# A change to a kernel

A Trainium2 kernel in Tile for eight cores. Each change is traced through the code before it is run; then its result is given, and at the end why.

## The inputs

From the reference program:

~~~python
D_MODEL = 1024
BATCH = 1
SEQ = 1024
DEPTH = 1
CHUNK = 64
EPS = 1e-6
RWKV_HEAD = 64
RWKV_HEADS = 8
RWKV_WIDTH = RWKV_HEADS * RWKV_HEAD
DECAY_LORA = 64
ICLR_LORA = 64
GATE_LORA = 128
GN_EPS = 64e-5
MLSTM_HEADS = 4
MLSTM_DK = 64
MLSTM_DV = 128
MLSTM_QK = MLSTM_HEADS * MLSTM_DK
MLSTM_WIDTH = MLSTM_HEADS * MLSTM_DV
CONV_WIDTH = 4
GATE_SOFTCAP = 15.0
MIX_WIDTH = RWKV_WIDTH + MLSTM_WIDTH
RWKV_COLS = 3 * RWKV_WIDTH + DECAY_LORA + ICLR_LORA + GATE_LORA
MLSTM_COLS = 2 * MLSTM_QK + 2 * MLSTM_WIDTH + 2 * MLSTM_HEADS
IN_COLS = RWKV_COLS + MLSTM_COLS
N_GROUPS = 4
EXPERTS_PER_GROUP = 8
N_EXPERTS = N_GROUPS * EXPERTS_PER_GROUP
TOP_K = 2
D_EXPERT = 256
kernel_name = 'hybrid_rwkv7_mlstm_hmoe_block'
~~~

The reference program's inputs, by name, type and shape, before any split over the cores:

~~~text
x: bfloat16 [1, 1024, 1024]
c: bfloat16 [1, 1024]
ada_w: bfloat16 [1, 1024, 6144]
ada_b: bfloat16 [1, 6144]
mix_norm_w: bfloat16 [1, 1024]
w_in: bfloat16 [1, 1024, 3336]
rwkv_mu: bfloat16 [1, 1792]
rwkv_w0: bfloat16 [1, 512]
rwkv_w_up: bfloat16 [1, 64, 512]
rwkv_a0: bfloat16 [1, 512]
rwkv_a_up: bfloat16 [1, 64, 512]
rwkv_g_up: bfloat16 [1, 128, 512]
rwkv_k_k: bfloat16 [1, 512]
rwkv_k_a: bfloat16 [1, 512]
rwkv_r_k: bfloat16 [1, 8, 64]
rwkv_gn_w: bfloat16 [1, 512]
rwkv_gn_b: bfloat16 [1, 512]
mlstm_conv_w: bfloat16 [1, 4, 512]
mlstm_conv_b: bfloat16 [1, 512]
mlstm_i_b: bfloat16 [1, 4]
mlstm_f_b: bfloat16 [1, 4]
mlstm_hn_w: bfloat16 [1, 512]
w_out: bfloat16 [1, 1024, 1024]
ffn_norm_w: bfloat16 [1, 1024]
moe_w_group: bfloat16 [1, 1024, 4]
moe_b_group: bfloat16 [1, 4]
moe_w_router: bfloat16 [1, 1024, 32]
moe_b_router: bfloat16 [1, 32]
moe_w_gate: bfloat16 [1, 32, 1024, 256]
moe_w_up: bfloat16 [1, 32, 1024, 256]
moe_w_down: bfloat16 [1, 32, 256, 1024]
final_norm_w: bfloat16 [1024]
~~~

## The kernel

This version passes the check below. Parts that the changes do not touch are left out, as marked.

~~~python
import concourse.bass as bass
from concourse import mybir
F32 = mybir.dt.float32
BF = mybir.dt.bfloat16
I32 = mybir.dt.uint32
FH = mybir.dt.float16
ALU = mybir.AluOpType
AF = mybir.ActivationFunctionType
AX = mybir.AxisListType
ALL = ("core_a", "core_b", "hbm")
GROUPS = [list(range(8))]
DECAY_C = 0.6065306597126334
# ... lines 13 to 32 left out
def exchange(tc, out_ap, in_ap, stream=None, **kw):
    with tc.collective(replica_groups=GROUPS, shared_outs=[out_ap],
                       shared_ins=[in_ap] if "reduce" in kw else [], sems=1, stream=stream) as cc:
        (recv,) = cc.sems
        inc = cc.remote_dma_broadcast_einops(out_ap, in_ap, remote_sem=recv, **kw)
        cc.wait_inc(recv, inc, acquire=[out_ap],
                    acquire_for_writing=[in_ap] if "reduce" in kw else [])
def kernel(tc, ins, outs):
    nc = tc.nc
    out = outs[0]
    pid = nc.partition_id()
    hid = pid // 2
    V, A, G, T, SP = nc.vector, nc.scalar, nc.gpsimd, nc.tensor, nc.sync
# ... lines 46 to 49 left out
    with tc.sbuf_pool(name="const", bufs=1) as cp, tc.sbuf_pool(name="mid", bufs=1) as mp, \
            tc.psum_pool(name="ps", bufs=8) as pp, \
            tc.tile_pool(name="dram", bufs=1, space=bass.MemoryType.DRAM) as dp:
        def ps(dt=F32, n=512):
            return pp.tile([128, n], dt, name="psb", tag="psb")
        def ct(shape, dt=F32, name=None, pool=cp):
            return pool.tile(shape, dt, name=name, tag=name)
        ms = tc.manual_schedule(engines={mybir.EngineType.PE, mybir.EngineType.DVE, mybir.EngineType.Activation})
        ms.__enter__()
        sA = tc.sbuf_pool(name="stA", bufs=1, side="right")
        ap_ = sA.__enter__()
        sE = tc.sbuf_pool(name="stE", bufs=1)
        ae_ = sE.__enter__()
        warm = ct([1, 2], F32, "warm")
        V.memset(warm[:], 0.0)
        A.activation(out=warm[:, 1:2], in_=warm[:, 0:1], func=AF.Tanh)
        rows = lambda ap: ap.rearrange("(j p) -> j p", p=128)
        prC = ct([8, 128], BF, "prC")
        SP.dma_start(out=prC[:], in_=rows(ins["c"][0, :]))
        adaw = ct([128, 8, 768], BF, "adaw", ae_)
        adaw_v = ins["ada_w"][0].rearrange("(j p) c -> p j c", p=128)
        for q in range(2):
# ... lines 72 to 85 stand in the diff
            SP.dma_start(out=prow[3 + i:4 + i, 0:64], in_=ins[n][0].unsqueeze(0))
        SP.dma_start(out=prow[7:8, 0:64], in_=ins["rwkv_r_k"][0])
        for i, n in enumerate(("rwkv_gn_w", "rwkv_gn_b", "mlstm_hn_w")):
            SP.dma_start(out=prow[8 + i:9 + i, 0:64], in_=ins[n][0].unsqueeze(0))
        SP.dma_start(out=prow[11:13, :], in_=rows(ins["rwkv_mu"][0, 1536:1792]))
        SP.dma_start(out=prow[13:17, :].rearrange("k (h c) -> k h c", h=2),
                    in_=ins["mlstm_conv_w"][0].rearrange("k (h c) -> k h c", h=2)[:, :, bass.ds(hid * 64, 64)])
        SP.dma_start(out=prow[17:18, :].rearrange("k (h c) -> k h c", h=2),
                    in_=ins["mlstm_conv_b"][0:1, :].rearrange("k (h c) -> k h c", h=2)[:, :, bass.ds(hid * 64, 64)])
        ifb_b = ct([8, 2], BF, "ifb_b")
        SP.dma_start(out=ifb_b[:, 0:1], in_=ins["mlstm_i_b"][0, bass.ds(hid, 1)].unsqueeze(0).to_broadcast([8, 1]))
        SP.dma_start(out=ifb_b[:, 1:2], in_=ins["mlstm_f_b"][0, bass.ds(hid, 1)].unsqueeze(0).to_broadcast([8, 1]))
        wa_b = ct([128, 64], BF, "wa_b")
        SP.dma_start(out=wa_b[0:64, :], in_=ins["rwkv_w_up"][0])
# ... lines 100 to 111 stand in the diff
        G.affine_select(out=ident[:], in_=ident[:], pattern=[[-1, 128]], compare_op=ALU.not_equal,
                        fill=1.0, base=0, channel_multiplier=1)
        identb = ct([128, 128], BF, "identb")
        V.tensor_copy(out=identb[:], in_=ident[:])
        ones = ct([128, 128], F32, "ones")
        V.memset(ones[:], 1.0)
        mhalf = ct([128, 16], F32, "mhalf")
        V.memset(mhalf[:], -0.5)
        bdo = ct([128, 128], F32, "bdo")
        V.memset(bdo[:], 0.0)
        V.memset(bdo[0:64, 0:64], 1.0)
        V.memset(bdo[64:128, 64:128], 1.0)
        mstr = ct([128, 2, 128], F32, "mstr")
        G.affine_select(out=mstr[:, 0, :], in_=bdo[:], pattern=[[1, 128]], compare_op=ALU.is_gt,
                        fill=0.0, base=0, channel_multiplier=-1)
        G.affine_select(out=mstr[:, 1, :], in_=bdo[:], pattern=[[1, 128]], compare_op=ALU.is_ge,
                        fill=0.0, base=0, channel_multiplier=-1)
        mones = ct([128, 128], FH, "mones")
        V.memset(mones[:], -1.0)
        ident16 = ct([128, 128], FH, "ident16")
        V.tensor_copy(out=ident16[:], in_=ident[:])
# ... lines 133 to 155 left out
        for q in range(2):
            V.tensor_copy(out=id64[64 * q:64 * q + 64, :], in_=ident[64 * q:64 * q + 64, 64 * q:64 * q + 64])
# ... lines 158 to 168 left out
        xTo = ct([128, 8, 128], BF, "xTo", ae_)
        xT = ct([128, 8, 1024], BF, "xT", ap_)
        rbo = ct([128, 128], F32, "rbo", ae_)
        rb = ct([128, 1024], F32, "rb", ap_)
        def rstd_of(src, tagp, n, eps, width, mp=None):
            junk = ct([128, 1024], F32, "sqj", mp)
            ss = ct([128, 1], F32, tagp + "ss")
            A.activation(out=junk[:, 0:width], in_=src, func=AF.Square, accum_out=ss[:])
            V.tensor_scalar(out=ss[:], in0=ss[:], scalar1=1.0 / n, scalar2=eps, op0=ALU.mult, op1=ALU.add)
            r = ct([128, 1], F32, tagp + "r")
            G.tensor_tensor(out=r[:], in0=ss[:], in1=mhalf[:, 0:1], op=ALU.pow)
            return r
        def x_T(R):
            pt = pp.tile([128, 1024], BF, name="psb", tag="psb")
            for j in range(8):
                T.transpose(pt[:, 128 * j:128 * j + 128],
                            xt[:, 128 * j:128 * j + 128] if R < 0 else xall[:, R, 128 * j:128 * j + 128], identb[:])
            pv = pt[:, :].rearrange("p (j t) -> p j t", j=8)
            dst = xTo[:] if R < 0 else xT[:, :, 128 * R:128 * R + 128]
            if R % 2 == 0:
# ... lines 189 to 205 stand in the diff
        V.tensor_copy(out=cc[:], in_=pA[:, 0:8])
        sg = ct([128, 8], F32, "sg")
        A.activation(out=sg[:], in_=cc[:], func=AF.Tanh, scale=0.5)
        sc = ct([128, 8], F32, "sc")
        V.tensor_scalar(out=sg[:], in0=sg[:], scalar1=0.5, scalar2=0.5, op0=ALU.mult, op1=ALU.add)
        V.tensor_mul(out=sc[:], in0=sg[:], in1=cc[:])
        def split3(dst, src, tagp):
            V.tensor_copy(out=dst[:, :, 0], in_=src)
            d1 = ct([128, 8], F32, tagp + "d1")
            V.tensor_tensor(out=d1[:], in0=src, in1=dst[:, :, 0], op=ALU.subtract)
            V.tensor_copy(out=dst[:, :, 1], in_=d1[:])
# ... lines 217 to 237 stand in the diff
        wse = wsend[:].rearrange("p (h two) f -> p h two f", two=2)
        V.tensor_copy(out=wsend[:, :, 0:64], in_=v8(0))
        V.tensor_copy(out=wsend[:, :, 64:128], in_=v8(512))
        A.copy(out=wsend[:, :, 128:192], in_=v8(1024))
        A.copy(out=wsend[:, :, 192:256], in_=v8(RW + 1024))
        h4 = lambda c0, n: wrows[:, c0:c0 + 4 * n].rearrange("p (h f) -> p h f", h=4)
        for two in range(2):
            V.tensor_copy(out=wse[:, :, two, 256:320], in_=h4(RW, 64))
            V.tensor_copy(out=wse[:, :, two, 320:384], in_=h4(RW + 256, 64))
            V.tensor_copy(out=wse[:, :, two, 512:514],
                          in_=wrows[:, RW + 1536:RW + 1544].rearrange("p (g h) -> p h g", g=2))
# ... lines 249 to 261 stand in the diff
        aT = ct([128, 2, 8], F32, "aT")
        for i, off in ((0, 8), (1, 32)):
            V.scalar_tensor_tensor(out=aT[:, i, :], in0=modf[:, off:off + 8], scalar=1.0, in1=pcA[:, 8 * i:8 + 8 * i],
                                   op0=ALU.add, op1=ALU.mult)
        sh3 = ct([128, 8, 3], BF, "sh3")
        split3(sh3, modf[:, 0:8], "sh")
        whi = ct([128, 8, 770], BF, "whi", ap_)
        wlo = ct([128, 8, 770], FH, "wlo", ap_)
        def split_w(src, s0, c0, n, js=range(8)):
            for j in js:
                A.activation(out=whi[:, j, c0:c0 + n], in_=src[:, j, s0:s0 + n], func=AF.Copy, scale=aT[:, 0, j:j + 1])
                V.scalar_tensor_tensor(out=wlo[:, j, c0:c0 + n], in0=src[:, j, s0:s0 + n], scalar=aT[:, 0, j:j + 1],
                                       in1=whi[:, j, c0:c0 + n], op0=ALU.mult, op1=ALU.subtract)
        split_w(wl, 0, 514, 256)
        pbB = ps()
        for j in range(8):
            st, sp_ = j == 0, j == 7
            T.matmul(pbB[0:3, 256:512], lhsT=sh3[:, j, :], rhs=wl[:, j, :], start=st, stop=sp_)
        brl = ct([3, 256], F32, "brl", ae_)
        V.tensor_copy(out=brl[:], in_=pbB[0:3, 256:512])
        pbc = ps()
        for i in range(2):
            T.matmul(pbc[:, i:i + 1], lhsT=brl[:, 128 * i:128 * i + 128], rhs=ones[0:3, 0:1], start=True, stop=True)
        lb = ct([128, 2], F32, "lb")
        V.tensor_copy(out=lb[:], in_=pbc[:, 0:2])
        lsend = ct([128, 2, 128], F32, "lsend", ae_)
        for i in range(2):
            p_ = ps()
            for j in range(8):
                for (w_, st, sp_) in ((whi, j == 0, False), (wlo, False, j == 7)):
                    T.matmul(p_[:, 0:128], lhsT=w_[:, j, 514 + 128 * i:642 + 128 * i], rhs=xTo[:, j, :], start=st, stop=sp_)
            V.tensor_tensor(out=lsend[:, i, :], in0=p_[:, 0:128], in1=rbo[:], op=ALU.mult)
            V.tensor_scalar(out=lsend[:, i, :], in0=lsend[:, i, :], scalar1=lb[:, i:i + 1], scalar2=None, op0=ALU.add)
# ... lines 295 to 303 stand in the diff
            pt = ps()
            for q in range(4):
                T.matmul(pt[:, 128 * q:128 * q + 128], lhsT=ones[:], rhs=dg[:, 4 * hh + q, :], start=True, stop=True)
            A.copy(out=rb[:, 512 * hh:512 * hh + 512], in_=pt[:])
        pad = {n: ct([128, 513], F32, "pad" + n, mp) for n in "rkv"}
        oraw = ct([128, 1024], F32, "oraw", mp)
        qraw = ct([128, 1027], F32, "qraw", mp)
        VG = ct([128, 8, 130], F32, "VG", mp)
        def proj(c0, hh):
            p_ = ps()
            for j in range(8):
                for (w_, st, sp_) in ((whi, j == 0, False), (wlo, False, j == 7)):
                    T.matmul(p_[:], lhsT=w_[:, j, c0:c0 + 128], rhs=xT[:, j, 512 * hh:512 * hh + 512], start=st, stop=sp_)
            return p_
        def fold(p_, base, t, hh):
            V.tensor_tensor(out=t[64 * hh:64 * hh + 64, 1:513], in0=p_[base:base + 64, :],
                            in1=rb[base:base + 64, 512 * hh:512 * hh + 512], op=ALU.mult)
        def edge(t, i):
            V.tensor_copy(out=t[0:64, 0:1], in_=nfb[0:64, i:i + 1])
            V.tensor_copy(out=t[64:128, 0:1], in_=t[0:64, 512:513])
        V.tensor_copy(out=prow[0:11, 64:128], in_=prow[0:11, 0:64])
        pP = pp.tile([128, 64], BF, name="psb", tag="psb")
        T.transpose(pP[:, 0:18], prow[:], identb[0:18, 0:18])
        pcol = ct([128, 18], F32, "pcol")
        V.tensor_copy(out=pcol[:], in_=pP[:, 0:18])
        pom = ct([128, 18], F32, "pom")
        V.tensor_scalar(out=pom[:], in0=pcol[:], scalar1=-1.0, scalar2=1.0, op0=ALU.mult, op1=ALU.add)
        col = lambda i: pcol[:, i:i + 1]
        om = lambda i: pom[:, i:i + 1]
        w0, a0, k_k, k_a, r_k, gn_w, gn_b, hn_w = (col(i) for i in range(3, 11))
        cvw = pcol[:, 13:18]
        ph = ct([128, 18], F32, "ph")
        V.tensor_scalar(out=ph[:], in0=pcol[:], scalar1=0.5, scalar2=None, op0=ALU.mult)
        w0h, a0h, kah, hnh = (ph[:, i:i + 1] for i in (3, 4, 6, 10))
        kao = ct([128, 1], F32, "kao")
        V.tensor_scalar(out=kao[:], in0=kah, scalar1=-1.0, scalar2=1.0, op0=ALU.mult, op1=ALU.add)
        ifb = ct([8, 2], F32, "ifb")
        V.tensor_scalar(out=ifb[:], in0=ifb_b[:], scalar1=1.0 / 15.0, scalar2=None, op0=ALU.mult)
        wa = ct([128, 64], F32, "wa")
# ... lines 343 to 353 stand in the diff
            T.matmul(pbA[0:3, 0:384], lhsT=sh3[:, j, :], rhs=wrecv[:, j, 0:384], start=st, stop=sp_)
        pbB = ps()
        for j in range(8):
            st, sp_ = j == 0, j == 7
            T.matmul(pbB[0:3, 0:130], lhsT=sh3[:, j, :], rhs=wrecv[:, j, 384:514], start=st, stop=sp_)
        brw = ct([3, 514], F32, "brw", ap_)
        A.copy(out=brw[:, 0:384], in_=pbA[0:3, 0:384])
        A.copy(out=brw[:, 384:514], in_=pbB[0:3, 0:130])
        pbc = ps()
        for i in range(3):
            for hf in range(2):
                T.matmul(pbc[64 * hf:64 * hf + 64, i:i + 1], lhsT=brw[:, 64 * i:64 * i + 64], rhs=ones[0:3, 0:1], start=True, stop=True)
        for i in range(2):
            T.matmul(pbc[:, 3 + i:4 + i], lhsT=brw[:, 128 + 128 * i:256 + 128 * i], rhs=ones[0:3, 0:1], start=True, stop=True)
        pbv = ps()
        T.matmul(pbv[:, 0:130], lhsT=ones[0:3, :], rhs=brw[:, 384:514], start=True, stop=True)
        fb = ct([128, 5], F32, "fb")
        V.tensor_copy(out=fb[:], in_=pbc[:, 0:5])
        nfb = ct([128, 5], F32, "nfb")
        V.tensor_scalar(out=nfb[:], in0=fb[:], scalar1=-1.0, scalar2=None, op0=ALU.mult)
        vmb = ct([128, 130], F32, "vmb")
        V.tensor_copy(out=vmb[:], in_=pbv[:, 0:130])
        cvb = ct([128, 2], F32, "cvb")
        V.tensor_reduce(out=cvb[:, 0:1], in_=cvw[:, 0:4], axis=AX.X, op=ALU.add)
        V.scalar_tensor_tensor(out=cvb[:, 1:2], in0=cvb[:, 0:1], scalar=fb[:, 4:5], in1=cvw[:, 4:5], op0=ALU.mult, op1=ALU.add)
        fbh = ct([128, 1], F32, "fbh")
        V.tensor_scalar(out=fbh[:], in0=fb[:, 3:4], scalar1=0.5, scalar2=None, op0=ALU.mult)
        def proj_vo():
            for hh in range(2):
                p_ = proj(128, hh)
                fold(p_, 0, pad["v"], hh)
                V.tensor_tensor(out=oraw[64:128, 512 * hh:512 * hh + 512], in0=p_[64:128, :],
                                in1=rb[64:128, 512 * hh:512 * hh + 512], op=ALU.mult)
                yield
            edge(pad["v"], 2)
        def proj_qk():
            for hh in range(2):
                p_ = proj(256, hh)
                V.tensor_tensor(out=qraw[:, 3 + 512 * hh:515 + 512 * hh], in0=p_[:], in1=rb[:, 512 * hh:512 * hh + 512],
                                op=ALU.mult)
                yield
            V.tensor_copy(out=qraw[:, 0:3], in_=nfb[:, 4:5].to_broadcast([128, 3]))
        def proj_vm():
            for R in range(8):
                p_ = ps()
                for j in range(8):
                    for (w_, st, sp_) in ((whi, j == 0, False), (wlo, False, j == 7)):
                        T.matmul(p_[:, 0:130], lhsT=xT[:, j, 128 * R:128 * R + 128], rhs=w_[:, j, 384:514], start=st, stop=sp_)
                V.scalar_tensor_tensor(out=VG[:, R, :], in0=p_[:, 0:130], scalar=mod[:, R, 6:7], in1=vmb[:],
                                       op0=ALU.mult, op1=ALU.add)
                yield
        def misc_a():
# ... lines 406 to 412 left out
            for half in range(2):
                G.dma_start(out=wout[64 * half:64 * half + 64, :, :],
                             in_=ins["w_out"][0, 512 * half:512 * half + 512, :].rearrange("(r p) d -> p r d", p=64))
            return wout
        wr = ct([128, 8, 36], BF, "wr")
        G.dma_start(out=wr[:, :, 0:4], in_=ins["moe_w_group"][0].rearrange("(j p) c -> p j c", p=128))
        G.dma_start(out=wr[:, :, 4:36], in_=ins["moe_w_router"][0].rearrange("(j p) c -> p j c", p=128))
        brow = ct([128, 36], BF, "brow")
        G.dma_start(out=brow[:, 0:4], in_=ins["moe_b_group"][0:1, :].to_broadcast([128, 4]))
        G.dma_start(out=brow[:, 4:36], in_=ins["moe_b_router"][0:1, :].to_broadcast([128, 32]))
        fwb = ct([128, 1024], BF, "fwb")
        G.dma_start(out=fwb[:], in_=ins["final_norm_w"][:].unsqueeze(0).to_broadcast([128, 1024]))
        def misc_b():
# ... lines 426 to 431 left out
            T.transpose(pmr[0:32, 0:128], mrw[:].rearrange("p a j -> p (a j)"), ident[:])
            mrt = ct([32, 128], F32, "mrt", ap_)
            A.copy(out=mrt[:], in_=pmr[0:32, 0:128])
            mdr = dp.tile([4, 1024], F32, name="mdr")
            SP.dma_start(out=mdr[:, :].rearrange("a (j p) -> (a j) p", p=128), in_=mrt[:])
            return mrw, mdr
        def late_rows():
# ... lines 439 to 441 left out
            SP.dma_start(out=gm[:], in_=mdr[0:2, :].unsqueeze(0).to_broadcast([128, 2, 1024]))
            SP.dma_start(out=shr[:], in_=mdr[2:3, :].to_broadcast([128, 1024]))
            SP.dma_start(out=gfr[:], in_=mdr[3:4, :].to_broadcast([128, 1024]))
# ... lines 445 to 460 left out
        SHARE = {"PTe": "at", "Pe": "bt", "Qe": "kt", "Qh": "bh", "P2": "kh", "Q2": "sq", "RHS": "lw", "SA": "lg", "DT32": "qsg", "UW": "shtmpf", "qtm": "shtmpf", "rkp": "sq", "PT": "sig", "WM": "cs",
                 "X": "csp", "D": "rn", "DT": "kkn", "AT16": "eGm", "yr": "eG", "kw": "kr", "yc0": "rr", "yc1": "km"}
# ... lines 463 to 465 left out
        S_ = {}
# ... lines 467 to 484 left out
        idb = ident[:].unsqueeze(1).to_broadcast([128, 8, 128])
        id16b = ident16[:].unsqueeze(1).to_broadcast([128, 8, 128])
        def rw_prep():
# ... lines 488 to 490 left out
            yield
# ... lines 492 to 497 left out
            yield
            kr = shift(pad["k"], 1, "kr")
            sq = xt_([128, 512], "sq")
            A.activation(out=sq[:], in_=kr[:], func=AF.Square, scale=k_k)
            sig = xt_([128, 512], "sig")
            A.activation(out=sig[:], in_=pw[:], func=AF.Tanh, bias=w0h, scale=0.5)
            V.tensor_scalar(out=sig[:], in0=sig[:], scalar1=0.5, scalar2=0.5, op0=ALU.mult, op1=ALU.add)
            at = xt_([128, 512], "at")
            A.activation(out=at[:], in_=pa[:], func=AF.Tanh, bias=a0h, scale=0.5)
            rr = shift(pad["r"], 0, "rr")
            yield
            pn = ps()
            T.matmul(pn[:], lhsT=bdo[:], rhs=sq[:], start=True, stop=True)
            rn = xt_([128, 512], "rn")
            V.tensor_scalar(out=rn[:], in0=pn[:], scalar1=1e-24, scalar2=None, op0=ALU.max)
            cs = xt_([128, 512], "cs")
            V.tensor_tensor_scan(out=cs[:], data0=rmask[:], data1=sig[:], initial=0.0, op0=ALU.mult, op1=ALU.add)
            csp = xt_([128, 512], "csp")
            V.tensor_tensor(out=csp[:], in0=cs[:], in1=sig[:], op=ALU.subtract)
            km = xt_([128, 512], "km")
            V.tensor_scalar(out=km[:], in0=at[:], scalar1=kah, scalar2=kao[:], op0=ALU.mult, op1=ALU.add)
# ... lines 519 to 535 stand in the diff
            V.scalar_tensor_tensor(out=kkn[:], in0=kr[:], scalar=k_k, in1=rn[:], op0=ALU.mult, op1=ALU.mult)
            eGm = xt_([128, 512], "eGm")
            A.activation(out=eGm[:], in_=cs[:], func=AF.Exp, scale=DECAY_C)
            A.activation(out=csp[:], in_=csp[:], func=AF.Exp, scale=-DECAY_C)
            eG = xt_([128, 512], "eG")
            A.activation(out=eG[:], in_=cs[:], func=AF.Exp, scale=-DECAY_C)
            KR = xt_([128, 4, 2, 128], "KR")
            bt = xt_([128, 512], "bt")
            V.scalar_tensor_tensor(out=bt[:], in0=at[:], scalar=1.0, in1=kkn[:], op0=ALU.add, op1=ALU.mult)
            V.scalar_tensor_tensor(out=bt[:], in0=bt[:], scalar=0.5, in1=eGm[:], op0=ALU.mult, op1=ALU.mult)
            V.tensor_tensor(out=KR[:, :, 0, :], in0=v4(kkn), in1=v4(csp), op=ALU.mult)
            V.tensor_tensor(out=KR[:, :, 1, :], in0=v4(rr), in1=v4(eG), op=ALU.mult)
            kt = xt_([128, 512], "kt")
            V.tensor_mul(out=kt[:], in0=km[:], in1=eGm[:])
            gC = c8(eG)[:, :, 63:64].to_broadcast([128, 8, 64])
            bh = xt_([128, 512], "bh")
            V.tensor_tensor(out=c8(bh), in0=c8(bt), in1=gC, op=ALU.mult)
            kh = xt_([128, 512], "kh")
            V.tensor_tensor(out=c8(kh), in0=c8(kt), in1=gC, op=ALU.mult)
            S_.update(locals())
            yield
# ... lines 557 to 569 left out
            S_.update(locals())
            yield
        def rw_main():
            KR, bt, kt, bh, kh, vr, dE, dEe = (S_[n] for n in ("KR", "bt", "kt", "bh", "kh", "vr", "dE", "dEe"))
# ... lines 574 to 577 left out
            for b in (0, 4, 1, 5, 2, 6, 3, 7):
# ... lines 579 to 588 left out
                for i, srct in enumerate((KR[P_, k, 0, :], bh[P_, C_], kh[P_, C_], vr[P_, C_])):
                    T.transpose(p3[:, 64 * i:64 * i + 64], srct, ident[P_, P_])
                A.copy(out=TM[:, b].rearrange("p i c -> p (i c)"), in_=p3[:, 0:256])
                yield
# ... lines 593 to 603 left out
            pd0 = pp.tile([128, 1024], FH, name="psb", tag="psb")
            for b in range(8):
                T.transpose(pd0[:, 128 * b:128 * b + 128], DT[:, b], ident16[:])
            A.copy(out=D[:].rearrange("p b t -> p (b t)"), in_=pd0[:])
            yield
# ... lines 609 to 615 left out
            for lv in range(1, 6):
# ... lines 617 to 619 left out
                for q in range(2):
# ... lines 621 to 624 left out
                    A.copy(out=fl(X, q), in_=px[:])
# ... lines 626 to 638 left out
                yield
# ... lines 640 to 643 left out
            for q in range(2):
# ... lines 645 to 648 left out
                A.copy(out=fl(SA, q), in_=px[:])
            yield
# ... lines 651 to 656 left out
            yield
# ... lines 658 to 663 left out
            yield
# ... lines 665 to 674 left out
            b3 = lambda p_: p_[:].rearrange("p (b c) -> p b c", c=64)
# ... lines 676 to 684 left out
            A.copy(out=Qe[O_], in_=b3(pq_)[O_])
            yield
# ... lines 687 to 696 left out
            for q in range(2):
                h_, s_ = slice(64 * q, 64 * q + 64), slice(4 * q, 4 * q + 4)
                A.copy(out=P2[h_, s_], in_=b3(p2a)[h_, s_])
                V.tensor_copy(out=Q2[h_, s_], in_=b3(p2b)[h_, s_])
            for q in range(2):
                h_, s_ = slice(64 * q, 64 * q + 64), slice(4 * q, 4 * q + 4)
                V.tensor_tensor(out=PTe[h_, s_], in0=dEe[h_, s_], in1=b3(pr_)[h_, s_], op=ALU.add)
                A.copy(out=Qh[h_, s_], in_=Qe[O_, s_])
            yield
# ... lines 706 to 711 left out
            S_.update(locals())
            yield
        def rw_chain():
            TM, UW, WM, AT, AK, P2, Q2, PTe, Qh, hr = (S_[n] for n in ("TM", "UW", "WM", "AT", "AK", "P2", "Q2", "PTe", "Qh", "hr"))
            S = xt_([128, 17, 64], "S")
            yr = xt_([128, 8, 64], "yr")
            V.memset(S[0:64, 0, :], 0.0)
# ... lines 719 to 721 left out
            S_.update(locals())
            for b in range(8):
                k = b % 4
                h_ = hr(b)
                if b < 7:
                    p1 = ps()
                    n_ = hr(b + 1)
                    T.matmul(p1[n_, 0:64], lhsT=P2[h_, b, :], rhs=S[h_, 2 * b, :], start=True, stop=True)
                    V.tensor_tensor(out=S[n_, 2 * b + 2, :], in0=Q2[h_, b, :], in1=p1[n_, 0:64], op=ALU.add)
                p1 = ps()
                T.matmul(p1[h_, 0:64], lhsT=PTe[h_, b, :], rhs=S[h_, 2 * b, :], start=True, stop=True)
                V.tensor_tensor(out=S[h_, 2 * b + 1, :], in0=Qh[h_, b, :], in1=p1[h_, 0:64], op=ALU.add)
# ... lines 734 to 736 left out
                A.copy(out=yr[:, b, :], in_=py[:, 0:64])
                yield
                p2 = ps()
                for cc_ in range(2):
                    T.matmul(p2[64 * cc_:64 * cc_ + 64, 0:64], lhsT=WM[h_, k, 64 * cc_:64 * cc_ + 64],
                             rhs=S[h_, 2 * b + cc_, :], start=True, stop=True)
# ... lines 743 to 745 left out
                yield
                if k == 3:
                    rs_half(mv[:, b - 3:b + 1, 1], grs[:, b - 3:b + 1], 64e-5, 1.0, "g%d" % (b // 4))
                    yield
# ... lines 750 to 758 left out
        def ml_prep():
# ... lines 760 to 763 left out
            for d in (1, 2, 3):
# ... lines 765 to 767 left out
                yield
            A.activation(out=qtm[:], in_=qk[:], func=AF.Tanh, scale=0.5)
            G.tensor_tensor(out=qtm[:], in0=qtm[:], in1=qk[:], op=ALU.mult)
            yield
            G.tensor_tensor(out=qk[:], in0=qtm[:], in1=qk[:], op=ALU.add)
            yield
            q8 = qk[0:64, :].rearrange("p (c t) -> p c t", t=128)
            kq = xt_([64, 8, 128], "kq")
            A.copy(out=kq[:].rearrange("p c t -> p (c t)"), in_=qk[64:128])
            S_["q8"], S_["kq"] = q8, kq
            yield
        def ml_gates():
            gp = ps()
            for g_ in range(2):
                T.transpose(gp[0:8, 128 * g_:128 * g_ + 128], VG[:, :, 128 + g_], ident[:])
            gates = xt_([8, 2, 128], "gates")
            for g_ in range(2):
                A.activation(out=gates[:, g_, :], in_=gp[0:8, 128 * g_:128 * g_ + 128], func=AF.Tanh,
                             scale=1.0 / 15.0, bias=ifb[:, g_:g_ + 1])
            V.memset(VG[:, :, 128:129], 1.0)
            lf = xt_([8, 128], "lf")
            A.activation(out=lf[:], in_=gates[:, 1, :], func=AF.Exp, scale=-15.0)
            osg = S_["osg"] = xt_([128, 1024], "osg")
            A.activation(out=osg[64:128], in_=oraw[64:128, :], func=AF.Tanh, bias=fbh[64:128, :], scale=0.5)
            G.tensor_scalar(out=osg[64:128], in0=osg[64:128], scalar1=1.0, scalar2=None, op0=ALU.add)
            S_["gates"], S_["lf"] = gates, lf
        def ml_ln():
            lf = S_["lf"]
            A.activation(out=lf[:], in_=lf[:], func=AF.Ln, bias=1.0)
        def ml_main():
            gates, q8, kq = S_["gates"], S_["q8"], S_["kq"]
            li = xt_([8, 128], "li")
            V.tensor_scalar(out=li[:], in0=gates[:, 0, :], scalar1=15.0, scalar2=None, op0=ALU.mult)
            lf = S_["lf"]
            V.tensor_scalar(out=lf[:], in0=lf[:], scalar1=-1.0, scalar2=None, op0=ALU.mult)
            gb = xt_([8, 2, 128], "gb")
            V.tensor_tensor_scan(out=gb[:, 0, :], data0=ones[0:8, :], data1=lf[:], initial=0.0, op0=ALU.mult, op1=ALU.add)
            V.tensor_tensor_scan(out=gb[:, 1, :], data0=lf[:], data1=li[:], initial=-1e30, op0=ALU.add, op1=ALU.max)
            yield
            pr = ps()
            for i in range(2):
                T.matmul(pr[0:1, 8 * i:8 * i + 8], lhsT=gb[:, i, 127:128], rhs=ident[0:8, 0:8], start=True, stop=True)
            grow = xt_([1, 4, 8], "grow")
            V.tensor_copy(out=grow[:, 0:2, :].rearrange("p a c -> p (a c)"), in_=pr[0:1, 0:16])
            V.memset(grow[:, 2, 0:1], 0.0)
            V.tensor_tensor_scan(out=grow[:, 3, :], data0=grow[:, 0, :], data1=grow[:, 1, :], initial=0.0,
                                 op0=ALU.add, op1=ALU.max)
            V.tensor_copy(out=grow[:, 2, 1:8], in_=grow[:, 3, 0:7])
# ... lines 816 to 818 left out
            yield
            pc = ps()
            for i in range(2):
                T.matmul(pc[0:8, i:i + 1], lhsT=grow[:, 2 + i, :], rhs=ones[0:1, 0:1], start=True, stop=True)
            T.matmul(pc[0:64, 8:16], lhsT=ones[0:1, 0:64], rhs=cwr[:], start=True, stop=True)
# ... lines 824 to 838 left out
            yield
            pq = ps()
            for i in range(3):
                T.transpose(pq[:, 8 * i:8 * i + 8], gq[:, 1 + i, :], ident[0:8, 0:8])
# ... lines 843 to 845 left out
            for q in range(2):
                pe = ps()
                T.matmul(pe[:], lhsT=ones[0:8, :], rhs=grx[:, 4 * q:4 * q + 4, :].rearrange("p c t -> p (c t)"), start=True, stop=False)
                T.matmul(pe[:], lhsT=gq[:, 4, :], rhs=sel[:, 4 * q:4 * q + 4, :].rearrange("p c t -> p (c t)"), start=False, stop=False)
                T.matmul(pe[:], lhsT=identb[:], rhs=cneg[:].rearrange("p c t -> p (c t)"), start=False, stop=True)
                A.activation(out=ex[:, 4 * q:4 * q + 4].rearrange("p c t -> p (c t)"), in_=pe[:], func=AF.Exp)
                yield
            kw = xt_([128, 8, 64], "kw")
            pk = ps()
            for c in range(8):
                T.transpose(pk[:, 64 * c:64 * c + 64], kq[:, c, :], ident[0:64, 0:64])
            V.tensor_tensor(out=kw[:], in0=pk[:].rearrange("p (c k) -> p c k", k=64),
                            in1=gT[:, 0, :].unsqueeze(2).to_broadcast([128, 8, 64]), op=ALU.mult)
            yield
            for q in range(2):
# ... lines 861 to 865 left out
                yield
# ... lines 867 to 876 left out
            def outp(c):
# ... lines 878 to 880 left out
                A.copy(out=num[:, c, :], in_=p5[:, 0:129])
# ... lines 882 to 884 left out
            S_["num"], S_["msc"] = num, msc
# ... lines 886 to 895 left out
            for c in range(8):
                if c < 7:
                    upd(c)
                yield
                outp(c)
                if c % 4 == 3:
                    fin(c // 4)
                yield
        def weave(*gens):
            gens = list(gens)
            while gens:
                for g in list(gens):
                    try:
                        next(g)
                    except StopIteration:
                        gens.remove(g)
        def chain(g1, g2, n):
            yield from g1
            for _ in range(n):
                yield next(g2, None)
        def run(g, n=100):
# ... lines 917 to 942 stand in the diff
        pools.append(mx2.__enter__())
        run(rp2)
        mlg = ml_main()
        rwm = rw_main()
        run(rwm, 2)
        lg = shift_full(lrecv[:, :, 1, :], 12, "lg")
        lgf = S_["lgf"] = lg[:].rearrange("p r t -> p (r t)")
        A.activation(out=lgf, in_=lgf, func=AF.Tanh, scale=0.5)
        G.tensor_scalar(out=lgf, in0=lgf, scalar1=0.5, scalar2=0.5, op0=ALU.mult, op1=ALU.add)
        pgt = ps()
        for hf in range(2):
            T.matmul(pgt[64 * hf:64 * hf + 64, :], lhsT=gu[:], rhs=S_["lgf"][:, 512 * hf:512 * hf + 512], start=True, stop=True)
        gt = S_["gt"] = xt_([128, 512], "gt")
        A.copy(out=gt[:], in_=pgt[:])
        rowgm, shr, gfr, wra, lrow = late_rows()
        ysend = ct([128, 8, 128], F32, "ysend", mp)
        mlp = ml_prep()
        weave(rwm, chain(mlp, mlg, 9))
        def assemble(q):
            gt, bon, osg, yr, mv, grs, num, msc = (S_[n] for n in ("gt", "bon", "osg", "yr", "mv", "grs", "num", "msc"))
# ... lines 963 to 965 left out
            for k in range(4):
# ... lines 967 to 971 left out
                T.transpose(p1[:, 128 * k:128 * k + 128], yn[:], ident[:])
# ... lines 973 to 994 left out
        exchange(tc, yrecv[:], ysend[:], rearrange="R p S f -> S p R f")
        yhi = ct([128, 8, 128], BF, "yhi", lp_)
        ylo = ct([128, 8, 128], FH, "ylo", lp_)
        A.copy(out=yhi[:], in_=yrecv[:])
        V.tensor_tensor(out=ylo[:], in0=yrecv[:], in1=yhi[:], op=ALU.subtract)
        V.tensor_copy(out=wgu[0:1, :, 0, 0:1], in_=yrecv[0:1, 0:4, 0:1])
        V.tensor_copy(out=wgu[0:1, :, 0, 256:257], in_=yrecv[0:1, 0:4, 0:1])
        V.tensor_copy(out=wdn[0:1, :, 0, 0:1], in_=yrecv[0:1, 0:4, 0:1])
        for e in range(4):
            SP.dma_start(out=wgu[:, e, :, 0:256], in_=ins["moe_w_gate"][0, e].rearrange("(j p) f -> p j f", p=128))
            SP.dma_start(out=wgu[:, e, :, 256:512], in_=ins["moe_w_up"][0, e].rearrange("(j p) f -> p j f", p=128))
            SP.dma_start(out=wdn[:, e, :, :], in_=ins["moe_w_down"][0, e].rearrange("(k p) d -> p k d", p=128))
# ... lines 1007 to 1010 left out
        for hh in range(2):
            pt = ps()
            for r in range(8):
                for (yx, st, sp_) in ((yhi, r == 0, False), (ylo, False, r == 7)):
                    T.matmul(pt[:], lhsT=yx[:, r, :], rhs=wout[:, r, 512 * hh:512 * hh + 512], start=st, stop=sp_)
            sl = slice(512 * hh, 512 * hh + 512)
            V.tensor_tensor(out=xm[:, sl], in0=rowgm[:, 0, sl], in1=pt[:], op=ALU.mult)
            V.tensor_tensor(out=xm[:, sl], in0=xm[:, sl], in1=xt[:, sl], op=ALU.add)
            A.activation(out=jnk[:, sl], in_=xm[:, sl], func=AF.Square, accum_out=ss2[:, hh:hh + 1])
            pt = ps()
            for q in range(4):
                T.transpose(pt[:, 128 * q:128 * q + 128], xm[:, 512 * hh + 128 * q:512 * hh + 128 * q + 128], ident[:])
            V.tensor_copy(out=xmT[:, 4 * hh:4 * hh + 2].rearrange("p j t -> p (j t)"), in_=pt[:, 0:256])
            A.copy(out=xmT[:, 4 * hh + 2:4 * hh + 4].rearrange("p j t -> p (j t)"), in_=pt[:, 256:512])
# ... lines 1025 to 1034 left out
        V.scalar_tensor_tensor(out=lgt[:], in0=pl[:, 0:36], scalar=r2, in1=lrow[:], op0=ALU.mult, op1=ALU.add)
        htok = ct([128, 1024], BF, "htok", lp_)
        V.scalar_tensor_tensor(out=jnk[:], in0=xm[:], scalar=r2, in1=rowgm[:, 1, :], op0=ALU.mult, op1=ALU.mult)
        V.tensor_tensor(out=htok[:], in0=jnk[:], in1=shr[:], op=ALU.add)
        hall = dp.tile([1024, 1024], BF, name="hall")
        exchange(tc, hall[:], htok[:], repeat="R p f -> S (R p) f")
        gmx = ct([128, 4], F32, "gmx")
        V.tensor_reduce(out=gmx[:, 0:1], in_=lgt[:, 0:4], axis=AX.X, op=ALU.max)
        V.tensor_scalar(out=gmx[:, 1:2], in0=gmx[:, 0:1], scalar1=-1.0, scalar2=None, op0=ALU.mult)
        gex = ct([128, 4], F32, "gex")
        A.activation(out=gex[:], in_=lgt[:, 0:4], func=AF.Exp, bias=gmx[:, 1:2], accum_out=gmx[:, 2:3])
        V.reciprocal(out=gmx[:, 3:4], in_=gmx[:, 2:3])
        goh = ct([128, 4], F32, "goh")
        V.tensor_scalar(out=goh[:], in0=lgt[:, 0:4], scalar1=gmx[:, 0:1], scalar2=None, op0=ALU.is_equal)
        gcum = ct([128, 4], F32, "gcum")
        V.tensor_tensor_scan(out=gcum[:], data0=ones[:, 0:4], data1=goh[:], initial=0.0, op0=ALU.mult, op1=ALU.add)
        V.tensor_scalar(out=gcum[:], in0=gcum[:], scalar1=1.0, scalar2=None, op0=ALU.is_equal)
        V.tensor_mul(out=goh[:], in0=goh[:], in1=gcum[:])
        el = ct([128, 4, 8], F32, "el")
        V.tensor_tensor(out=el[:], in0=lgt[:, 4:36].rearrange("p (g e) -> p g e", g=4),
                        in1=goh[:].unsqueeze(2).to_broadcast([128, 4, 8]), op=ALU.mult)
        selt = ct([128, 8], F32, "selt")
        V.tensor_reduce(out=selt[:], in_=el[:].rearrange("p g e -> p e g"), axis=AX.X, op=ALU.add)
        top = ct([128, 8], F32, "top")
        V.max(out=top[:], in_=selt[:])
# ... lines 1060 to 1062 left out
        V.tensor_scalar(out=oh[:, 0, :], in0=selt[:], scalar1=top[:, 0:1], scalar2=None, op0=ALU.is_equal)
        V.tensor_tensor_scan(out=cum[:], data0=ones[:, 0:8], data1=oh[:, 0, :], initial=0.0, op0=ALU.mult, op1=ALU.add)
        V.scalar_tensor_tensor(out=oh[:, 0, :], in0=cum[:], scalar=1.0, in1=oh[:, 0, :], op0=ALU.is_equal, op1=ALU.mult)
        V.tensor_scalar(out=rest[:], in0=oh[:, 0, :], scalar1=-1.0, scalar2=1.0, op0=ALU.mult, op1=ALU.add)
        V.scalar_tensor_tensor(out=oh[:, 1, :], in0=selt[:], scalar=top[:, 1:2], in1=rest[:], op0=ALU.is_equal, op1=ALU.mult)
        V.tensor_tensor_scan(out=cum[:], data0=ones[:, 0:8], data1=oh[:, 1, :], initial=0.0, op0=ALU.mult, op1=ALU.add)
        V.scalar_tensor_tensor(out=oh[:, 1, :], in0=cum[:], scalar=1.0, in1=oh[:, 1, :], op0=ALU.is_equal, op1=ALU.mult)
        tw = ct([128, 4], F32, "tw")
        V.tensor_tensor(out=tw[:, 0:1], in0=top[:, 1:2], in1=top[:, 0:1], op=ALU.subtract)
        A.activation(out=tw[:, 1:2], in_=tw[:, 0:1], func=AF.Exp)
        V.tensor_scalar(out=tw[:, 2:3], in0=tw[:, 1:2], scalar1=1.0, scalar2=None, op0=ALU.add)
        V.reciprocal(out=tw[:, 2:3], in_=tw[:, 2:3])
        V.scalar_tensor_tensor(out=tw[:, 2:3], in0=tw[:, 2:3], scalar=0.5, in1=gmx[:, 3:4], op0=ALU.mult, op1=ALU.mult)
        V.tensor_mul(out=tw[:, 3:4], in0=tw[:, 2:3], in1=tw[:, 1:2])
        wi = ct([128, 8], F32, "wi")
        V.tensor_scalar(out=wi[:], in0=oh[:, 0, :], scalar1=tw[:, 2:3], scalar2=None, op0=ALU.mult)
        V.scalar_tensor_tensor(out=wi[:], in0=oh[:, 1, :], scalar=tw[:, 3:4], in1=wi[:], op0=ALU.mult, op1=ALU.add)
        comb = ct([128, 4, 8], F32, "comb")
        V.tensor_tensor(out=comb[:], in0=goh[:].unsqueeze(2).to_broadcast([128, 4, 8]),
                        in1=wi[:].unsqueeze(1).to_broadcast([128, 4, 8]), op=ALU.mult)
        call = ct([128, 8, 4], F32, "call", lp_)
        exchange(tc, call[:], comb[:].rearrange("p g (h e) -> p (g h) e", h=2), rearrange="R p S f -> S p R f",
                 stream="b")
        m32 = ct([128, 8, 4], F32, "m32", lp_)
        V.tensor_scalar(out=m32[:], in0=call[:], scalar1=0.0, scalar2=None, op0=ALU.is_gt)
        mb = ct([128, 8, 4], BF, "mb", lp_)
        V.tensor_copy(out=mb[:], in_=m32[:])
# ... lines 1090 to 1094 left out
        V.tensor_copy(out=exb[:], in_=ex_[:])
# ... lines 1096 to 1101 left out
        V.scalar_tensor_tensor(out=posf, in0=ppos[:, 0:32], scalar=1.0, in1=m32[:].rearrange("p r e -> p (r e)"),
                               op0=ALU.add, op1=ALU.mult)
        V.tensor_scalar(out=posf, in0=posf, scalar1=-1.0, scalar2=None, op0=ALU.add)
        pos16 = ct([128, 4, 8], FH, "pos16", lp_)
        V.tensor_copy(out=pos16[:].rearrange("p e r -> p r e"), in_=pos[:])
        cmx = ct([128, 1], F32, "cmx", lp_)
        V.tensor_reduce(out=cmx[:], in_=ppos[:, 32:36], axis=AX.X, op=ALU.max)
        cnt = ct([128, 1], I32, "cnt", lp_)
        V.tensor_copy(out=cnt[:], in_=cmx[:])
        tk = ct([128, 8, 4, 4], FH, "tk", lp_)
        V.tensor_copy(out=tk[:, :, :, 0], in_=tid[:].unsqueeze(2).to_broadcast([128, 8, 4]))
        V.tensor_copy(out=tk[:, :, :, 1], in_=call[:])
        V.tensor_tensor(out=tk[:, :, :, 2], in0=call[:], in1=tk[:, :, :, 1], op=ALU.subtract)
        V.memset(tk[:, :, :, 3], 1.0)
        def chunk(ep):
            et = lambda shape, dt, n, e: ep.tile(shape, dt, name=n, tag="%s%d" % (n, e))
            xgs, cwts, igs = [], [], []
            for e in range(4):
# ... lines 1120 to 1135 left out
                G.indirect_dma_start(out=xg[:], out_offset=None, in_=hall[:, :],
                                     in_offset=bass.IndirectOffsetOnAxis(ap=ig[:, 0:1], axis=0))
                xgs.append(xg), cwts.append(cwt), igs.append(ig)
            def front(e):
                px = pp.tile([128, 1024], BF, name="psb", tag="psb")
                for j in range(8):
                    T.transpose(px[:, 128 * j:128 * j + 128], xgs[e][:, 128 * j:128 * j + 128], identb[:])
                xgT = ep.tile([128, 1024], BF, name="xgT", tag="xgT", bufs=3)
                V.tensor_copy(out=xgT[:, 0:512], in_=px[:, 0:512])
                A.copy(out=xgT[:, 512:1024], in_=px[:, 512:1024])
# ... lines 1146 to 1158 left out
            def down(e, ac):
# ... lines 1160 to 1169 left out
                G.indirect_dma_start(out=part[:, :], out_offset=bass.IndirectOffsetOnAxis(ap=igs[e][:, 1:2], axis=0),
# ... lines 1171 to 1173 left out
            for e in range(1, 4):
                if e < 3:
                    xs.append(front(e + 1))
                acs.append(gateup(e, xs[e]))
# ... lines 1178 to 1189 left out
        for hh in range(2):
            exchange(tc, y8[hh][:], part[0:1024, 512 * hh:512 * hh + 512], stream="c%d" % hh, rearrange="R (S p) f -> S p R f")
        for hh in range(2):
            sl = slice(512 * hh, 512 * hh + 512)
            pt = ps()
            for r in range(8):
                T.matmul(pt[:], lhsT=identb[:], rhs=y8[hh][:, r, :], start=(r == 0), stop=(r == 7))
            V.tensor_tensor(out=x2[:, sl], in0=gfr[:, sl], in1=pt[:], op=ALU.mult)
# ... lines 1198 to 1200 left out
        for hh in range(2):
# ... lines 1202 to 1205 left out
            exchange(tc, oall[:], ofin[:], stream="c%d" % hh, repeat="R p f -> S p R f")
            SP.dma_start(out=out[0].rearrange("(r p) d -> p r d", p=128)[:, :, sl], in_=oall[:])
# ... lines 1208 to 1211 left out
~~~

## The check

Each version is built for the chip and then run in the instruction-level simulator with its race detector on. The run must end, and the outputs must be finite and agree with the reference within bounds. A version can fail by a data race, a semaphore race, a deadlock, NaN or inf, wrong values, a read of memory that it has not written, or a refusal by the build. The simulator fills memory that was never written with NaN and refuses most reads of bytes that still belong to an earlier tile. Tile gives a tile its slot at its first write; tiles of one tag take their slots in the order in which the code first writes them, while other ready work may be reordered; a deadlock over slots is found when the kernel is built.

## Change 1, to the kernel above

~~~diff
--- before.py
+++ after.py
@@ -72,14 +72,18 @@
             SP.dma_start(out=adaw[:, 4 * q:4 * q + 4, :], in_=adaw_v[:, 4 * q:4 * q + 4, :])
         prA = ct([22, 128], BF, "prA")
         xt = ct([128, 1024], BF, "xt")
-        A.dma_start(out=xt[:], in_=ins["x"][0, bass.ds(pid * 128, 128), :])
         for i, n in enumerate(("mix_norm_w", "ffn_norm_w")):
             A.dma_start(out=prA[8 * i:8 + 8 * i, :], in_=rows(ins[n][0]))
         A.dma_start(out=prA[16:22, :], in_=rows(ins["ada_b"][0]))
+        A.dma_start(out=xt[:], in_=ins["x"][0, bass.ds(pid * 128, 128), :])
         wrows = ct([128, 3336], BF, "wrows", ae_)
         SP.dma_start(out=wrows[:], in_=ins["w_in"][0, bass.ds(pid * 128, 128), :])
         wl = ct([128, 8, 256], BF, "wl", ap_)
         SP.dma_start(out=wl[:], in_=ins["w_in"][0, :, 1536:1792].rearrange("(j p) c -> p j c", p=128))
+        xall = ct([128, 8, 1024], BF, "xall", ae_)
+        x_v = ins["x"][0].rearrange("(r p) d -> p r d", p=128)
+        for q in range(2):
+            SP.dma_start(out=xall[:, 2 * q:2 * q + 2, :], in_=x_v[:, 2 * q:2 * q + 2, :])
         prow = ct([18, 128], BF, "prow")
         SP.dma_start(out=prow[0:3, 0:64], in_=ins["rwkv_mu"][0, 0:1536].rearrange("(a c) -> a c", a=3)[:, bass.ds(pid * 64, 64)])
         for i, n in enumerate(("rwkv_w0", "rwkv_a0", "rwkv_k_k", "rwkv_k_a")):
@@ -100,12 +104,10 @@
         SP.dma_start(out=wa_b[64:128, :], in_=ins["rwkv_a_up"][0])
         gu_b = ct([128, 64], BF, "gu_b")
         SP.dma_start(out=gu_b[:], in_=ins["rwkv_g_up"][0])
-        xall = ct([128, 8, 1024], BF, "xall", ae_)
-        x_v = ins["x"][0].rearrange("(r p) d -> p r d", p=128)
         def load_x():
-            for q in range(4):
+            for q in range(2, 4):
                 V.tensor_copy(out=xall[0:1, 2 * q, 0:1], in_=wsend[0:1, 0, 0:1])
-            for q in range(4):
+            for q in range(2, 4):
                 SP.dma_start(out=xall[:, 2 * q:2 * q + 2, :], in_=x_v[:, 2 * q:2 * q + 2, :])
         ident = ct([128, 128], F32, "ident")
         G.memset(ident[:], 0.0)
@@ -189,17 +191,6 @@
                 V.tensor_copy(out=dst, in_=pv)
             else:
                 A.copy(out=dst, in_=pv)
-        x_T(-1)
-        r1 = rstd_of(xt[:], "r1", 1024.0, 1e-6, 1024, ae_)
-        dg = ct([128, 8, 128], F32, "dg", ap_)
-        V.tensor_scalar(out=dg[:, 0, :], in0=ident[:], scalar1=r1[:], scalar2=None, op0=ALU.mult)
-        pt = ps()
-        T.matmul(pt[:, 0:128], lhsT=ones[:], rhs=dg[:, 0, :], start=True, stop=True)
-        A.copy(out=rbo[:], in_=pt[:, 0:128])
-        pA = pp.tile([128, 64], BF, name="psb", tag="psb")
-        T.transpose(pA[:, 0:22], prA[:], identb[0:22, 0:22])
-        pcA = ct([128, 22], F32, "pcA")
-        V.tensor_copy(out=pcA[:], in_=pA[:, 0:22])
         pA = pp.tile([128, 64], BF, name="psb", tag="psb")
         T.transpose(pA[:, 0:8], prC[:], identb[0:8, 0:8])
         cc = ct([128, 8], F32, "cc")
@@ -217,21 +208,24 @@
             V.tensor_tensor(out=dst[:, :, 2], in0=d1[:], in1=dst[:, :, 1], op=ALU.subtract)
         sc3 = ct([128, 8, 3], BF, "sc3")
         split3(sc3, sc[:], "sc")
-        pm0, pm1 = ps(), ps()
-        for j in range(8):
-            T.matmul(pm0[0:3, :], lhsT=sc3[:, j, :], rhs=adaw[:, j, 0:512], start=(j == 0), stop=(j == 7))
-            T.matmul(pm1[0:3, 0:256], lhsT=sc3[:, j, :], rhs=adaw[:, j, 512:768], start=(j == 0), stop=(j == 7))
-        arow = ct([3, 768], F32, "arow", ae_)
-        V.tensor_copy(out=arow[:, 0:512], in_=pm0[0:3, :])
-        A.copy(out=arow[:, 512:768], in_=pm1[0:3, 0:256])
+        x_T(-1)
+        r1 = rstd_of(xt[:], "r1", 1024.0, 1e-6, 1024, ae_)
+        dg = ct([128, 8, 128], F32, "dg", ap_)
+        V.tensor_scalar(out=dg[:, 0, :], in0=ident[:], scalar1=r1[:], scalar2=None, op0=ALU.mult)
+        pt = ps()
+        T.matmul(pt[:, 0:128], lhsT=ones[:], rhs=dg[:, 0, :], start=True, stop=True)
+        A.copy(out=rbo[:], in_=pt[:, 0:128])
+        pA = pp.tile([128, 64], BF, name="psb", tag="psb")
+        T.transpose(pA[:, 0:22], prA[:], identb[0:22, 0:22])
+        pcA = ct([128, 22], F32, "pcA")
+        V.tensor_copy(out=pcA[:], in_=pA[:, 0:22])
         pmc = ps()
-        for i in range(6):
-            T.matmul(pmc[:, i:i + 1], lhsT=arow[:, 128 * i:128 * i + 128], rhs=ones[0:3, 0:1], start=True, stop=True)
-        modm = ct([128, 7], F32, "modm")
-        V.tensor_tensor(out=modm[:, 0:6], in0=pmc[:, 0:6], in1=pcA[:, 16:22], op=ALU.add)
-        V.tensor_copy(out=modm[:, 6:7], in_=r1[:])
-        mod = ct([128, 8, 7], F32, "mod")
-        exchange(tc, mod[:], modm[:], repeat="R p f -> S p R f")
+        pmv = pmc[:, 0:36].rearrange("p (h i c) -> p h i c", h=2, c=3)
+        for h in range(2):
+            for i in range(6):
+                for j in range(4 * h, 4 * h + 4):
+                    T.matmul(pmv[:, h, i, :], lhsT=adaw[:, j, 128 * i:128 * i + 128], rhs=sc3[:, j, :],
+                             start=(j == 4 * h), stop=(j == 4 * h + 3))
         RW = 1792
         wsend = ct([128, 8, 514], BF, "wsend", ae_)
         v8 = lambda c0: wrows[:, c0:c0 + 512].rearrange("p (s f) -> p s f", s=8)
@@ -249,13 +243,19 @@
         vm4 = h4(RW + 512, 128)
         A.copy(out=wse[:, :, 0, 384:512], in_=vm4)
         V.tensor_copy(out=wse[:, :, 1, 384:448], in_=vm4[:, :, 64:128])
+        modm = ct([128, 7], F32, "modm")
+        V.tensor_reduce(out=modm[:, 0:6], in_=pmv.rearrange("p h i c -> p i h c"), axis=AX.XY, op=ALU.add)
+        V.tensor_tensor(out=modm[:, 0:6], in0=modm[:, 0:6], in1=pcA[:, 16:22], op=ALU.add)
+        V.tensor_copy(out=modm[:, 6:7], in_=r1[:])
+        mod = ct([128, 8, 7], F32, "mod")
+        exchange(tc, mod[:], modm[:], repeat="R p f -> S p R f")
         V.tensor_copy(out=wse[:, :, 1, 448:512], in_=vm4[:, :, 0:64])
         wrecv = ct([128, 8, 514], BF, "wrecv", ap_)
         exchange(tc, wrecv[:], wsend[:], stream="b", rearrange="R p S f -> S p R f")
         load_x()
         part = dp.tile([1152, 1024], BF, name="part")
-        x_T(0)
-        x_T(1)
+        for R in range(4):
+            x_T(R)
         modt = ct([128, 48], F32, "modt")
         V.tensor_copy(out=modt[:].rearrange("p (r f) -> p r f", r=8), in_=mod[:, :, 0:6])
         modf = modt[:]
@@ -295,9 +295,7 @@
         lrecv = ct([128, 8, 2, 128], F32, "lrecv", mp)
         exchange(tc, lrecv[:].rearrange("p r i t -> p r (i t)"), lsend[:].rearrange("p i t -> p (i t)"),
                  repeat="R p f -> S p R f")
-        for R in range(2, 8):
-            x_T(R)
-            split_w(wrecv, 0, 0, 128, {2: (0,), 3: (1,), 4: (2, 3), 5: (4, 5), 6: (6,), 7: (7,)}[R])
+        split_w(wrecv, 0, 0, 128)
         for R in range(8):
             G.tensor_scalar(out=dg[:, R, :], in0=ident[:], scalar1=mod[:, R, 6:7], scalar2=None, op0=ALU.mult)
         for hh in range(2):
@@ -343,11 +341,14 @@
         V.tensor_copy(out=wa[:], in_=wa_b[:])
         gu = ct([128, 64], F32, "gu")
         V.tensor_copy(out=gu[:], in_=gu_b[:])
-        split_w(wrecv, 128, 128, 128)
+        split_w(wrecv, 384, 384, 130)
+        prk = [proj(0, 0)]
+        for R in range(4, 8):
+            x_T(R)
+        prk.append(proj(0, 1))
         for hh in range(2):
-            p_ = proj(0, hh)
-            fold(p_, 0, pad["r"], hh)
-            fold(p_, 64, pad["k"], hh)
+            fold(prk[hh], 0, pad["r"], hh)
+            fold(prk[hh], 64, pad["k"], hh)
         pbA = ps()
         for j in range(8):
             st, sp_ = j == 0, j == 7
@@ -519,17 +520,20 @@
             V.tensor_mul(out=km[:], in0=km[:], in1=kr[:])
             rkp = xt_([128, 512], "rkp")
             V.scalar_tensor_tensor(out=rkp[:], in0=rr[:], scalar=r_k, in1=km[:], op0=ALU.mult, op1=ALU.mult)
+            S_.update(locals())
             yield
             pb = ps()
             T.matmul(pb[:], lhsT=bdo[:], rhs=rkp[:], start=True, stop=True)
+            yield
             vr = shift(pad["v"], 2, "vr")
             bon = xt_([128, 512], "bon")
             V.tensor_tensor(out=bon[:], in0=vr[:], in1=pb[:], op=ALU.mult)
             S_.update(locals())
             yield
         def rw_prep2():
-            kr, rr, vr, at, cs, csp, km, rn = (S_[n] for n in ("kr", "rr", "vr", "at", "cs", "csp", "km", "rn"))
+            kr, rr, at, cs, csp, km, rn = (S_[n] for n in ("kr", "rr", "at", "cs", "csp", "km", "rn"))
             A.activation(out=rn[:], in_=rn[:], func=AF.Ln)
+            ml_ln()
             A.activation(out=rn[:], in_=rn[:], func=AF.Exp, scale=-0.5)
             yield
             kkn = xt_([128, 512], "kkn")
@@ -917,26 +921,26 @@
             for _ in range(n):
                 next(g, None)
         rp, pvo, pvm, pqk, rp2 = rw_prep(), proj_vo(), proj_vm(), proj_qk(), rw_prep2()
-        run(pvo, 1)
         edge(pad["r"], 0)
         edge(pad["k"], 1)
-        split_w(wrecv, 384, 384, 130)
+        run(rp, 1)
+        split_w(wrecv, 128, 128, 128)
+        run(pvm, 2)
         run(rp, 2)
         wout = misc_a()
+        run(pvm, 3)
         run(rp, 1)
-        run(pvo)
-        run(rp, 1)
+        run(pvm)
+        ml_gates()
+        run(rp2, 1)
+        run(pvo, 1)
         split_w(wrecv, 256, 256, 128)
-        run(pvm, 2)
         run(rp, 1)
         run(rp2, 1)
-        run(pvm, 4)
-        run(rp2, 1)
-        run(pvm)
+        run(pvo)
+        run(rp)
+        run(pqk)
         mrw, mdr = misc_b()
-        ml_gates()
-        run(pqk)
-        ml_ln()
         ms.__exit__(None, None, None)
         sA.__exit__(None, None, None)
         mx2 = tc.sbuf_pool(name="mix2", bufs=1, reuse_waits="tile", side="right")
~~~

### Trace

1. The diff, hunk by hunk.
 - Loads: the `xt` DMA on the Activation queue moves behind the `prA` loads. `xall` is made earlier, and its rows 0 to 3 (`q` = 0, 1) are loaded unconditionally.
 - `load_x`: its range becomes `range(2, 4)`.
 - `x_T(-1)`, `r1`, `dg`, `rbo`, `pcA` move behind `split3(sc3, ...)`.
 - The ada product becomes 48 column matmuls into `pmc[:, 0:36]`. `pm0`, `pm1` and `arow` disappear.
 - `modm` and the `mod` exchange move down among the `wsend` copies.
 - `x_T(0..3)` run before `modt`. `split_w(wrecv, 0, 0, 128)` loses its interleaving.
 - `split_w(384)` moves ahead of the r/k projection, and `prk` holds two banks around `x_T(4..7)`.
 - `rw_prep` gains a `S_.update` and a yield. `rw_prep2` drops `vr` and calls `ml_ln()`.
 - The driver after `def run` is reordered: `pvm` first, `ml_gates()` in the middle, `pvo` and `pqk` late.

2. Loads. `x_v` has index r = 0..7, and q = 0, 1 fills `xall[:, 0:4, :]`; `load_x` then fills q = 2, 3, that is rows 4 to 7. `x_T(0)` to `x_T(3)` read rows 0 to 3, and `x_T(4)` to `x_T(7)` read the rest after `load_x`. Every row has a writer before its reader. `load_x` is called after `wsend` exists, so the name resolves. `x_T(-1)` reads `xt`, loaded at the top; `identb` is written before.

3. Column matmuls. For h = 0, i = 0: j = 0..3, `lhsT` = `adaw[:, j, 0:128]` (BF, 128 by 128), `rhs` = `sc3[:, j, :]` (BF, 3 columns), output columns 0:3, start at j = 0. For h = 0, i = 1 the output is 3:6. For h = 1, i = 5 it is 18 + 15 = 33:36, with j = 4..7 and start at j = 4. Question: does a start wipe earlier sums in the same bank? The Trainium skill's PSUM page says the first matmul of a group clears only the written bits of the bank and quadrants, not the data. The groups run one after another, each finished before the next start, so no open group loses its bits. The sums stay readable.

4. The reduction `pmv.rearrange("p h i c -> p i h c")` over XY gives 6 values, each the sum of 2 × 3 entries: the two halves of the contraction times the three parts of `sc`. That equals the former row product followed by the ones-column sum. One PSUM input on Vector, FP32 out to SBUF: legal. `pcA[:, 16:22]` is written before. `r1` is written before `modm[:, 6:7]`. `mod` is exchanged before `modt` reads it.

5. Bank count for `pmc`: it stays live across `h4` copies that use no bank. Eight slots with tag `psb` suffice, since `pt` and `pA` have been consumed beforehand. Closed.

6. Projection of r and k. `proj(0, 0)` reads `xT[:, j, 0:512]`, written by `x_T(0..3)`, and `whi`/`wlo` columns 0:128, written by `split_w(wrecv, 0, 0, 128)`. `x_T(4..7)` takes four banks while `prk[0]` stays live; `proj(0, 1)` takes the sixth. First writes follow code order: prk0, four `pt`, prk1, all within 8 slots, with earlier banks already evacuated by instructions earlier on their engines. `fold` needs `rb`, written in the `hh` loop earlier. No cycle.

7. `rw_prep` by yields: y1, y2 (in the marked gaps), y3 after `rr`, y4 after `rkp` (new), y5 after `pb`, y6 after `bon`. Driver: `run(rp, 1)` reaches y1, `run(rp, 2)` y3, `run(rp, 1)` y4, which has `S_.update(locals())`. `run(rp2, 1)` then unpacks `kr, rr, at, cs, csp, km, rn`, all local in `rp` at y4: present. `ml_ln()` reads `S_["lf"]`, which `ml_gates()` sets one line before `run(rp2, 1)`: present.

8. `pb` is written at y5 and read when `run(rp)` resumes; between stand one `rp2` step and the second `pvo` projection, at most a few banks. `shift(pad["v"], 2, "vr")` runs after `run(pvo)` has finished with `edge(pad["v"], 2)`, so all of `pad["v"]` is written. Whether the lines left out at 557 to 569 name `vr` is not visible; nothing rests on it.

9. `pvm` needs `whi`/`wlo` columns 384:514, split before the r/k projection, and `mod`, `vmb`, `xT`, all earlier. It yields 8 times: `run(pvm, 2)`, `run(pvm, 3)`, then the rest, so `VG[:, 0:8, :]` is complete at `ml_gates()`. The transposes of `VG[:, :, 128 + g_]` have their data.

10. The other reads of `ml_gates()`: `ifb` and `fbh` come earlier. Then stands `A.activation(out=osg[64:128], in_=oraw[64:128, :], func=AF.Tanh, bias=fbh[64:128, :], scale=0.5)`. Question: who has written `oraw[64:128, 0:1024]` by now? The only printed writer is in `proj_vo`: `V.tensor_tensor(out=oraw[64:128, 512 * hh:512 * hh + 512], ...)`. That generator is `pvo`.

11. New driver order up to that call: `edge`, `edge`, `run(rp, 1)`, `split_w(wrecv, 128, ...)`, `run(pvm, 2)`, `run(rp, 2)`, `misc_a()`, `run(pvm, 3)`, `run(rp, 1)`, `run(pvm)`, `ml_gates()`. No `run(pvo...)` is in it. `run(pvo, 1)` comes two calls later and `run(pvo)` later still. A generator body does not execute until its first `next`, so neither half of `oraw` has a writer before the Tanh. Formerly `run(pvo, 1)` and `run(pvo)` both preceded `ml_gates()`.

12. Can scheduling save it? The Activation and Vector engines are under `manual_schedule`, and Tile orders accesses by the traced sequence: a write traced later is ordered after the read, not before. The Tanh therefore takes all 1024 columns of partitions 64 to 127 of `oraw` before any write. It is not a race, since the later write is ordered behind the read. `oraw` is a single `ct` in `mp`, so the bytes hold either NaN fill or an earlier owner's data. Nothing rewrites `osg` from `oraw` afterwards in printed lines.

13. Remaining places. `split_w(wrecv, 128, ...)` precedes `run(pvo, 1)`, and `split_w(wrecv, 256, ...)` precedes `run(pqk)`; `proj_qk` finishes before `ml_prep`. These hold.

14. Weighing: the projections, the ada rewrite and the generator counts stand up. The one certain fault, on every schedule, is the Tanh in `ml_gates()` reading `oraw` before `proj_vo` has run at all. A read of never-written bytes is expected to be stopped at that read, ahead of any NaN further down or any comparison of values.

Verdict before the run: it reads memory that it has not written, or goes out of bounds (chance of passing: 3 in 100).

### Result

The version read memory that it had not written, or went out of bounds.

~~~text
concourse.bass_interp.WorkerFailure: Worker process crashed during simulation: 1 (exit code 1), 2 (exit code 1), 3 (exit code 1), 4 (exit code 1), 5 (exit code 1), 6 (exit code 1), 7 (exit code 1), 8 (exit code 1)
Worker 1 raised RuntimeError: Attempt to read data for sbuf tensor oraw_520 (id: 67) accessed memory that's uninitialized
(The other workers' errors are in this exception's `raised`, and on stderr.)
~~~

## Trying a fix

Steps 10 to 12 found this fault: worker 1's uninitialized tensor oraw_520 is the `oraw` read by the `osg` Tanh in `ml_gates()`. One repair is to defer only the `osg` work past `run(pvo)`, because `ml_ln()` in `rw_prep2` needs `lf` early.

~~~diff
--- before.py
+++ after.py
@@ -792,7 +792,4 @@
             lf = xt_([8, 128], "lf")
             A.activation(out=lf[:], in_=gates[:, 1, :], func=AF.Exp, scale=-15.0)
-            osg = S_["osg"] = xt_([128, 1024], "osg")
-            A.activation(out=osg[64:128], in_=oraw[64:128, :], func=AF.Tanh, bias=fbh[64:128, :], scale=0.5)
-            G.tensor_scalar(out=osg[64:128], in0=osg[64:128], scalar1=1.0, scalar2=None, op0=ALU.add)
             S_["gates"], S_["lf"] = gates, lf
         def ml_ln():
@@ -939,4 +936,7 @@
         run(rp2, 1)
         run(pvo)
+        osg = S_["osg"] = xt_([128, 1024], "osg")
+        A.activation(out=osg[64:128], in_=oraw[64:128, :], func=AF.Tanh, bias=fbh[64:128, :], scale=0.5)
+        G.tensor_scalar(out=osg[64:128], in0=osg[64:128], scalar1=1.0, scalar2=None, op0=ALU.add)
         run(rp)
         run(pqk)
~~~

`run(pvo, 1)` and `run(pvo)` write both 512-column halves of `oraw[64:128]` before the Tanh is traced, and `osg` still exists before `assemble` takes it from `S_`. The tile is requested before `mx2` opens, as before, so it likely keeps its pool. What remains is a fault that the first read hid, or that the new place of the `osg` work might upset shared slots or banks. Neither shows in printed lines. Chance of passing: 84 in 100.

The patched version passed the check.

The pass confirms that deferring the `osg` lines past `run(pvo)` cures the fault, and no further fault showed in the check (the patched version was not run on a chip). It gives up only the early place of the `osg` work, while `ml_gates()` and `ml_ln()` keep their new places. The forecast's doubts about pool, slots and banks concerned partly left-out lines. The hunks were not tested one by one.

## Why change 1 failed

The deciding rule is Python generator order in the code together with the checker's rule on unwritten bytes: a generator executes nothing before its first `next`, and Tile takes dependencies from the traced order. In the earlier kernel `run(pvo, 1)` and the full `run(pvo)` protected these lines by standing before `ml_gates()`. A chip would be harmed as well: the gate in `osg` would be computed from leftover SBUF contents, and no printed line computes it again (not run).

The trace in hindsight. Steps 10 to 12 decided it: they found the sole printed writer, listed the driver calls before `ml_gates()`, and ruled out a rescue by scheduling.

Step 6 counts rightly: one tile for `proj(0, 0)`, four for `x_T` with R = 4 to 7, and the sixth for `proj(0, 1)`, with `prk[0]` live throughout. The eight slots hold the six.

Step 7 is false in placing y1 and y2 "in the marked gaps": both are printed bare `yield` lines that stand after the gaps. It also marks y4 as new: the yield after `rkp` was there before, and the added one is y5, after the matmul into `pb`. Its count fits the printed lines. Step 8 is false in saying that nothing rests on whether the left-out lines 557 to 569 name `vr`: `rw_prep2` no longer unpacks it, so a read of that name there would have stopped the build, and the failed run, which crashed only during simulation, already rules this out. Step 12 left open whether the bytes were unwritten or an earlier tile's; the message says uninitialized. The patched version passed, so the check found no second fault behind this one.

To carry over. When a driver of generators is reordered, list for each plain function call and each generator step the buffers it reads, and check that the generator writing them has already been advanced past those writes.
